# A change to a kernel

A Trainium2 kernel in Tile. Each change is traced through the code before it is run; then its result is given, and at the end why.

## The inputs

From the reference program:

~~~python
D_MODEL = 1024
BATCH = 1
SEQ = 1024
DEPTH = 1
GRID_W = 64
N_HEADS = 8
HEAD_DIM = 64
ATTN_WIDTH = N_HEADS * HEAD_DIM
CONV_WIDTH = D_MODEL // 2
CONV_K = 3
WIN_ROWS_MAX = 8
WIN_COLS = 16
Q_COL_BLOCK = 16
KEY_COL_SPAN = 32
D_FF = 4 * D_MODEL
EPS = 1e-6
NEG_INF = -1e30
PROJ_SPLITS = [ATTN_WIDTH, ATTN_WIDTH, ATTN_WIDTH, CONV_WIDTH, CONV_WIDTH, CONV_WIDTH, D_MODEL]
PROJ_WIDTH = 3 * ATTN_WIDTH + 3 * CONV_WIDTH + 2 * D_MODEL
kernel_name = "hybrid_natten2d_shortconv_gated_encoder"
_drawn_inputs = setup_inputs
def setup_inputs(seed: int = 0) -> dict:
    key = jax.random.key(seed)
    ks = jax.random.split(key, 16)
    f32 = jnp.float32
    def nrm(k, shape, scale):
        return jax.random.normal(k, shape, f32) * scale
    return {
        "x": nrm(ks[0], (BATCH, SEQ, D_MODEL), 1.0),
        "norm1_g": 1.0 + nrm(ks[1], (DEPTH, D_MODEL), 0.02),
        "w_in": nrm(ks[2], (DEPTH, D_MODEL, PROJ_WIDTH), D_MODEL ** -0.5),
        "q_norm_g": 1.0 + nrm(ks[3], (DEPTH, HEAD_DIM), 0.02),
        "k_norm_g": 1.0 + nrm(ks[4], (DEPTH, HEAD_DIM), 0.02),
        "rpb": nrm(ks[5], (DEPTH, N_HEADS, 2 * WIN_ROWS_MAX - 1, 2 * WIN_COLS - 1), 0.5),
        "conv_w": nrm(ks[6], (DEPTH, CONV_K, CONV_WIDTH), CONV_K ** -0.5),
        "w_attn_branch": nrm(ks[7], (DEPTH, ATTN_WIDTH, D_MODEL), ATTN_WIDTH ** -0.5),
        "w_conv_branch": nrm(ks[8], (DEPTH, CONV_WIDTH, D_MODEL), CONV_WIDTH ** -0.5),
        "w_o": nrm(ks[9], (DEPTH, D_MODEL, D_MODEL), D_MODEL ** -0.5),
        "norm2_g": 1.0 + nrm(ks[10], (DEPTH, D_MODEL), 0.02),
        "w_mlp_in": nrm(ks[11], (DEPTH, D_MODEL, D_FF), D_MODEL ** -0.5),
        "w_mlp_out": nrm(ks[12], (DEPTH, D_FF, D_MODEL), D_FF ** -0.5),
    }
def setup_inputs(seed=0):
    import zlib
    import numpy as np
    out = dict(_drawn_inputs(seed))
    spreads = {}
    factors = {'norm1_g': 2.842, 'q_norm_g': 22.906, 'k_norm_g': 28.354, 'norm2_g': 12.19, 'rpb': 34.065}
    for name, (base, spread) in spreads.items():
        noise = np.random.default_rng([zlib.crc32(name.encode()), seed]).standard_normal(out[name].shape)
        drawn = base * np.exp(spread * noise) if base else spread * noise
        out[name] = __import__('jax').numpy.asarray(drawn.astype(out[name].dtype))
    for name, factor in factors.items():
        out[name] = (out[name] * factor).astype(out[name].dtype)
    return out
~~~

## The kernel

This version passes the check below. Parts that the changes do not touch are left out, as marked.

~~~python
from contextlib import ExitStack
from itertools import islice
import numpy as np
import concourse.bass as bass
import concourse.tile as tile
from concourse import mybir
from concourse._compat import with_exitstack
F32 = mybir.dt.float32
F16 = mybir.dt.float16
BF16 = mybir.dt.bfloat16
I32 = mybir.dt.int32
AF = mybir.ActivationFunctionType
OP = mybir.AluOpType
# ... lines 14 to 22 left out
def plan():
# ... lines 24 to 29 left out
    for n in range(8):
        p.append((("S" if n else "G", n), block("w_in", [(3072 + 128 * n, 128), (4096 + 128 * n, 128)], 4)))
        if n % 2 == 0:
            p += branch(n // 2)
    p += [(("O", j), block("w_o", [(512 * j, 512)])) for j in range(2)]
    for q in range(16):
        p.append((("1", q), block("w_1", [(128 * q, 128), (2048 + 128 * q, 128)], 4)))
    for s in range(4):
        p.append((("2", s), [("w_2", 4 * s + k, 2, [(c, 512)]) for c in (0, 512) for k in (0, 2)]))
        p.append((("X", s), [("w_2", 16 + 4 * s + k, 2, [(c, 512)]) for c in (0, 512) for k in (0, 2)]))
    return p
@with_exitstack
def encoder_block(ctx: ExitStack, tc: tile.TileContext, x, weights, cols, gqk, rel, masks, out):
    nc = tc.nc
    V, A, G, T, SP = nc.vector, nc.scalar, nc.gpsimd, nc.tensor, nc.sync
    base = ctx.enter_context(tc.tile_pool(name="base", bufs=1))
    rawp = ctx.enter_context(tc.tile_pool(name="rawp", bufs=5))
    wsp = ctx.enter_context(tc.tile_pool(name="wsp", bufs=2))
    dram = ctx.enter_context(tc.tile_pool(name="dram", bufs=1, space=bass.MemoryType.DRAM))
    psum = ctx.enter_context(tc.tile_pool(name="psum", bufs=2, space=bass.MemoryType.PSUM))
# ... lines 50 to 52 left out
        return psum.tile([128, 512], F32, name="ps_" + tag, tag=tag, bufs=banks[tag])
    def bank16(tag):
        return psum.tile([128, 1024], F16, name="ps16_" + tag, tag=tag, bufs=banks[tag])
# ... lines 56 to 65 left out
            assert kind != "keep"
            a[1] = a[0]
        a[1] += n
        return slice(a[1] - n, a[1])
    def keep(n=1):
        return cols_of("keep", n)
    def tmp(n=1):
        return cols_of("tmp", n)
    def at(c, i, n=1):
        return slice(c.start + i, c.start + i + n)
    def mul(a, b, out=None):
        out = out or tmp(a.stop - a.start)
        V.tensor_tensor(sc[:, out], sc[:, a], sc[:, b], op=OP.mult)
        return out
    def pow2(mx, top, s, inv, floor=True, more=0):
        if floor:
            V.tensor_scalar(sc[:, mx], sc[:, mx], 1e-30, None, op0=OP.max)
            yield
        V.tensor_scalar(sci[:, inv], sci[:, mx], EXP, None, op0=OP.bitwise_and)
        yield
        V.tensor_scalar(sci[:, s], sci[:, inv], -1.0, float((254 + top) << 23), op0=OP.mult, op1=OP.add)
        V.tensor_scalar(sci[:, inv], sci[:, inv], 1.0, float(-(top + more) * (1 << 23)), op0=OP.mult, op1=OP.add)
        yield
    fg, bg = [], []
    WAIT = "w"
    def advance(g):
        try:
            return next(g) or True
        except StopIteration:
            return False
    def step(n=1):
        for _ in range(n):
            for g in list(fg):
                if not advance(g):
                    fg.remove(g)
    def tick(n=1):
        for _ in range(n):
            i = 0
            while i < len(bg):
                r = advance(bg[i])
                if not r:
                    bg.pop(i)
                elif r == WAIT and side[0]:
# ... lines 109 to 114 stand in the diff
    def flush():
        forced[0] = True
        while bg:
# ... lines 118 to 124 stand in the diff
            yield WAIT
    def built(*chs):
        forced[0] = True
        while not all(ch.split for ch in chs):
            tick()
            step()
        forced[0] = False
    ones, turn = base.tile([128, 132], BF16, name="ones"), [0]
    V.memset(ones, 1.0)
    def ones_col():
        turn[0] = (turn[0] + 1) % 4
        return ones[:, 128 + turn[0]:129 + turn[0]]
    def all_sum(a, out, bk, floor, lag=1):
        T.matmul(bk[:, 0:1], ones[:, 0:128], a, start=True, stop=True)
        yield
        yield from apart(units[0], lag)
        V.tensor_scalar(sc[:, out], bk[:, 0:1], floor, None, op0=OP.max)
        yield
    def unit(mms, post=None, steps=0, ticks=0):
        for ps, l, r, a, b in mms:
            T.matmul(ps, l, r, start=a, stop=b)
        units[0] += 1
        work[0] += len(mms) * mms[0][0].shape[-1]
        settle()
        if post:
            late.append(post)
        for i in range(max(steps, ticks)):
            if i < steps:
                step()
            if i < ticks:
                tick()
    def settle():
        while late:
            late.pop(0)()
    wpool = {"ws": wsp}
    loads, loaded, done, vhome, held, limit = [], [0], [0], [], [0], [10 ** 6]
    def load_into(t, ch, p):
        m = ch.widths[p][0] * ch.widths[p][1]
        SP.dma_start(t, bass.AP(tensor=weights.tensor, offset=weights.offset + ch.offs[p], ap=[[m, 128], [1, m]]))
    def load_upto(n):
        while loaded[0] < min(n - held[0], limit[0], len(loads)):
            ch, p = loads[loaded[0]]
            loaded[0] += 1
            t = rawp.tile([128, 1024], F32, name="raw")
            load_into(t[:, :ch.widths[p][0] * ch.widths[p][1]], ch, p)
            ch.raw.append(t)
    class Chunk:
        def __init__(self, kind, widths, tag, rows, half, more):
            self.kind, self.bank = kind, {"V": "o", "Q": "o", "K": "s", "C": "d"}.get(kind)
            self.tag, self.rows, self.widths, self.more = tag, rows, widths, more
            self.offs = []
            self.raw, self.ready, self.half = [], more > 0, half
            self.split = False
        def prep(self):
            n = len(self.widths)
            nk = sum(k for k, _ in self.widths)
            rm, a, b, s = (cols_of("prep", i) for i in (nk, 1, 1, 1))
            self.inv = keep()
            tot = sum(k * w for k, w in self.widths)
            if self.kind in "QKCG" or self.half:
                self.parts = vhome[0][:, 1] if self.half else wsp.tile([128, 2, tot], F16, name="w16_ws", tag="ws")
                for p, (k, w) in enumerate(self.widths):
                    while len(self.raw) <= p:
# ... lines 188 to 193 stand in the diff
                V.tensor_tensor(c, sc[:, a], sc[:, gm2], op=OP.mult)
                if not self.half:
                    yield from apart(units[0], 2 if self.kind == "Q" else 3)
                yield from all_sum(c, b, bank(self.bank) if self.bank else anybank(), 1e-36, not self.half)
                yield from pow2_half(b, 14, s, self.inv, more=self.more)
            else:
                yield from self.largest(rm, a, b)
                yield from pow2(b, 14, s, self.inv, False, more=self.more)
            V.tensor_scalar(sc[:, rm], sc[:, self.rows], sc[:, s], None, op0=OP.mult)
            yield
            while done[0] < self.first or self.tag not in wpool:
                yield WAIT
            if self.half is not None:
                if not self.half:
                    vhome.append(wsp.tile([128, 2, 2, tot], F16, name="w16_v", tag="ws"))
                self.parts = vhome[0][:, self.half]
            elif self.kind not in "QKCG":
                self.parts = wpool[self.tag].tile([128, 2, tot], F16, name="w16_" + self.tag, tag=self.tag)
            f = o = 0
            todo = []
            for p, (k, w) in enumerate(self.widths):
                todo.append((p, [(i * w, w, rm.start + o + i) for i in range(k)], f))
                f += k * w
                o += k
            prev = None
            for it in todo + [None]:
                if prev:
                    p, parts, f = prev
                    for o, m, c in parts:
                        hi, lo = (self.parts[:, w, f + o:f + o + m] for w in range(2))
                        V.scalar_tensor_tensor(lo, self.raw[p][:, o:o + m], sc[:, c:c + 1], hi,
# ... lines 225 to 233 stand in the diff
                prev = it
                self.split = it is None
                yield
        def largest(self, rm, a, b):
            o = 0
            for p, (k, w) in enumerate(self.widths):
                while len(self.raw) <= p:
# ... lines 241 to 246 stand in the diff
                yield WAIT
            mul(rm, self.rows, rm)
            yield
            V.tensor_reduce(sc[:, a], sc[:, rm], axis=AX, op=OP.max, apply_absolute_value=True)
            c = ones_col()
            V.tensor_copy(c, sc[:, a])
            if self.kind != "V":
                yield from apart(units[0], 3 if self.kind != "O" else 1 + (self is cO[1]))
            yield from all_sum(c, b, bank(self.bank) if self.bank else anybank(), 1e-30, self.kind != "V")
    def push(*chunks):
        for ch in chunks:
            bg.append(ch.prep())
    rowsA, rowsB, rowsM = keep(4), keep(4), keep(8)
    consts = keep(28)
    g1, g2, gm2 = at(consts, 0, 8), at(consts, 20, 8), keep()
    rows = {"A": lambda j: rowsA, "B": lambda j: rowsB, "O": lambda j: rowsM}
    chunks, offset = {}, 0
    for (kind, j), pieces in plan():
        ch = chunks[kind, j] = Chunk(kind, [(nk, sum(n for _, n in cs)) for _, _, nk, cs in pieces],
                                     {"A": "wa", "B": "wb"}.get(kind, "ws"), rows.get(kind, lambda j: g1)(j),
                                     j if kind == "V" else None, 9 if kind in "VQKCGS" else 0)
        ch.first = len(loads)
        for p, (k, w) in enumerate(ch.widths):
            ch.offs.append(offset)
            if kind != "X" and (kind, j) != ("1", 0) and (kind, j, p) != ("1", 1, 1):
                loads.append((ch, p))
            offset += 128 * k * w
    cG, cS = chunks["G", 0], {n: chunks["S", n] for n in range(1, 8)}
    cV, cConv, cA, cB, cO, c1, c2, c2x = ([chunks[k, j] for j in range(n)] for k, n in
                                              (("V", 2), ("C", 4), ("A", 4), ("B", 4), ("O", 2),
                                               ("1", 16), ("2", 4), ("X", 4)))
    cQ, cK = chunks["Q", 0], chunks["K", 0]
    cG.bank = cA[0].bank = cB[0].bank = "d"
    pqk, pln = ExitStack(), ExitStack()
    wqk = pqk.enter_context(tc.tile_pool(name="pqk", bufs=2, side="right"))
    w1p = pln.enter_context(tc.tile_pool(name="pln", bufs=2, side="right"))
    xt = base.tile([128, 8, D], F32, name="xt", tag="Q")
    u16 = base.tile([128, 4, 2, D], F16, name="u16", tag="K")
    def load_x(b):
        SP.dma_start(xt[:, b], x[b * 128:(b + 1) * 128, :])
    gq = wqk.tile([128, 2, HD], F32, name="gq", bufs=1)
    warm = tmp()
    V.memset(sc[:, warm], 1.0)
# ... lines 290 to 305 left out
    V.tensor_scalar(ident, idi, 0.0, None, op0=OP.is_equal)
    UT = base.tile([128, 2, 8, S], F16, name="uT", tag="U")
    VT = base.tile([128, 8, 2, 512], F16, name="vT", tag="V")
# ... lines 309 to 314 left out
        yield from pow2(m, top, s, inv, floor=False)
# ... lines 316 to 339 left out
    def norm(xin, sq, u, y):
        ss = tmp()
        A.activation(sq, xin, AF.Square, accum_out=sc[:, ss])
        yield
        yield from rstd(ss, D, y, 9)
        A.activation(u[:, 0], xin, AF.Copy, scale=sc[:, y])
        yield
        V.scalar_tensor_tensor(u[:, 1], xin, sc[:, y], u[:, 0], op0=OP.mult, op1=OP.subtract)
    def ln_trans(u16, b, dst):
        for s in range(2):
# ... lines 350 to 354 left out
            if s == 0:
                A.activation(o, i, AF.Copy)
# ... lines 357 to 364 left out
    def tok_mms(ps, act, b, ch, nk, w, c, n=512):
        return group(ps, [(act(sa, k)[:, b * 128:(b + 1) * 128], ch.parts[:, sw, k * w + c:k * w + c + n])
                          for k in range(nk) for sa, sw in PASSES])
    def ch_mms(ps, act, half, ch, nk, w, c):
        return group(ps, [(ch.parts[:, sw, k * w + c:k * w + c + 128], act(sa, k)[:, half * 512:half * 512 + 512])
# ... lines 370 to 378 left out
    def sforms():
        for mark, n, split in SFORM:
            yield from apart(mark, 0)
            pair = xt[:, n:n + 5:4]
            if not split:
                assert turned[0] >= n + 5
                for b in (n, n + 4):
                    A.activation(xt[:, b], xt[:, b], AF.Copy, scale=sc[:, at(ys, b)])
                z = [xt[:, b, c:c + 512] for b in (n, n + 4) for c in (0, 512)]
                for o, a, b, op in ((3, 2, 3, OP.subtract), (2, 0, 2, OP.subtract),
                                    (0, 3, 0, OP.subtract), (1, 1, 0, OP.add)):
# ... lines 390 to 394 left out
            A.activation(v4[:, :, :, 0], f, AF.Copy)
            yield
            V.tensor_tensor(v4[:, :, :, 1], f, v4[:, :, :, 0], op=OP.subtract)
            fg.append(sform_store(n, v))
    def sform_store(n, v):
        yield from apart(units[0], 1)
        A.dma_start(GS[:, n], v)
        formed[0] = n + 1
    def ln_step(b, n=1):
        for _ in range(n):
            advance(ln[b])
# ... lines 406 to 410 left out
    def v_unit(b, j, steps, ticks):
        ps = bank("ds"[b % 2])
        n, c = (512, 0) if j is None else (256, 256 * j)
        def post():
            hi, lo = (VT[:, b, s, c:c + n] for s in range(2))
            A.activation(hi, ps[:, :n], AF.Copy, scale=2.0 ** -20)
            V.scalar_tensor_tensor(lo, ps[:, :n], 2.0 ** -20, hi, op0=OP.mult, op1=OP.subtract)
# ... lines 418 to 422 left out
    tick()
    ln_step(1)
    tick(3)
    ln_step(0)
    ln_step(1)
    tick(4)
# ... lines 429 to 437 left out
    tick(2)
# ... lines 439 to 442 left out
    tick(1)
    v_unit(1, 0, 0, 0)
    tick(7)
# ... lines 446 to 448 left out
    tick(2)
    ln_step(3, 5)
    fg.append(qk_gain())
    fg.append(sforms())
    for p in range(11):
# ... lines 454 to 456 left out
        if p == 1:
            step()
            tick(2)
        elif p and p < 6:
            v_unit(p % 3, p // 3, 1, 2)
        elif p > 5:
# ... lines 463 to 484 left out
    def qk_vec(ps, inv, kind, res):
        qs = wqk.tile([128, 512], F32, name="qs", bufs=3)
        sq = wqk.tile([128, 512], F32, name="sq", bufs=1)
        A.activation(qs, ps, AF.Copy, scale=sc[:, inv])
# ... lines 489 to 505 left out
        A.activation(t[:, :, 0], q4, AF.Copy)
        yield
        V.tensor_tensor(t[:, :, 1], q4, t[:, :, 0], op=OP.subtract)
        res.append(t)
    q16 = {}
    todo = [("q", b) for b in range(8)] + [("k", b) for b in range(8)]
    def finish_qk(n):
        kind, b = todo[n]
        while not q16[n]:
            step()
        dst = QD.rearrange("p a e w t -> p (a e w) t") if kind == "q" else KD
        SP.dma_start_transpose(dst[:, :, b * 128:(b + 1) * 128], q16.pop(n)[0].rearrange("p h w r d -> p (h w r d)"))
    for n, (kind, b) in enumerate(todo):
# ... lines 519 to 523 left out
        def post(ps=ps, kind=kind, n=n, ch=ch):
            fg.append(qk_vec(ps, ch.inv, kind, q16[n]))
        unit(tok_mms(ps, actU, b, ch, 8, 512, 0), post, 4, 6 if 4 < n < 8 else 3)
        if n == 3:
            forced[0] = True
            while formed[0] < 4:
                step()
            forced[0] = False
# ... lines 532 to 537 left out
            wbias = pbias.enter_context(tc.tile_pool(name="pbias", bufs=2))
            mk = wbias.tile([128, 2, 384], BF16, name="mk", bufs=1)
            SP.dma_start(mk, masks)
            cneg, cinv = keep(), keep()
            V.tensor_scalar(sc[:, cneg], sc[:, isgq], -(2.0 ** -15), None, op0=OP.mult)
            V.tensor_scalar(sc[:, cinv], sc[:, sgq], 2.0 ** 15, None, op0=OP.mult)
            bias = {0: bias_load(0)}
        if n >= 3:
            finish_qk(n - 3)
        if n in (5, 6):
            bias_make(*bias[0], n - 5)
        if b == 7:
            flush()
    settle()
    conv_ready = {}
    def conv_start(j):
        ch = cConv[j]
        ch.cwj = cols_of("prep", 3)
        V.tensor_scalar(sc[:, ch.cwj], sc[:, at(consts, 8 + 3 * j, 3)], sc[:, ch.inv], None, op0=OP.mult)
    conv_start(0)
    push(cConv[1])
    first = [bank("o"), bank("o")]
    for half in range(2):
        unit(ch_mms(first[half], actU, half, cConv[0], 8, 384, 0), None, 8, 4)
        finish_qk(13 + half)
    while not q16[15]:
        step()
    settle()
    finish_qk(15)
    settle()
    drain()
    pqk.close()
    p2 = ExitStack()
    w2p = p2.enter_context(tc.tile_pool(name="p2", bufs=2))
    def perm(t, half=None):
        v = t.rearrange("p (r b c) -> p b r c", r=16, b=8)
        return v if half is None else v[:, 4 * half:4 * half + 4]
    def conv_post(j, g, half, ps, d):
        ch = cConv[j]
        p3 = ps.rearrange("p (b r c) -> p b r c", b=4, r=16)
        if g == 0:
            if half == 0:
                d["z"] = w2p.tile([128, S + 2], F32, name="z", bufs=1)
# ... lines 581 to 590 stand in the diff
            return
        while not d.get("taps"):
# ... lines 593 to 617 stand in the diff
        yield from pow2_half(m, 14, s, inv)
# ... lines 619 to 626 stand in the diff
            G.tensor_tensor(bl[:, b:b + 2], pv[:, b:b + 2], bh[:, b:b + 2], op=OP.subtract)
    def conv_mms(first):
        for j in range(4):
            if j:
                flush()
                conv_start(j)
            if 0 < j < 3:
                push(cConv[j + 1])
            elif j == 3:
                side[0] = True
                push(cG, cA[0], cB[0])
            d = {}
            for g in range(3):
                for half in range(2):
                    if j == 0 and g == 0:
                        ps = first[half]
                    else:
                        ps = bank("d")
                        yield from ch_mms(ps, actU, half, cConv[j], 8, 384, 128 * g)
                    conv_q.append(conv_post(j, g, half, ps, d))
    conv_q, conv_live, conv_tail = [], [], []
    for k in range(4):
# ... lines 649 to 661 stand in the diff
    st, obank = {}, {}
    def rng(i):
        lo, hi = max(i - 1, 0), min(i + 1, 7)
        return lo, hi - lo + 1
    def at_qk(s):
        p, i, e = steps[s]
        lo, nb = rng(i)
        ps = bank("s")
        for w in range(2):
            T.matmul(ps[:, :nb * 128], QD[:, p, e, w, i * 128:(i + 1) * 128],
                     KD[:, 2 * p + e, lo * 128:(lo + nb) * 128], start=w == 0, stop=w == 1)
        st[s] = {"ps": ps, "n": nb * 128}
    def at_max(s):
        p, i, e = steps[s]
        d = st[s]
        t, m = bias[p]
        if 0 < i < 7:
            bm = m[:, e]
        else:
            bm = (t[:, e, 1:3] if i == 0 else t[:, e, 0:2]).rearrange("p b k -> p (b k)")
        z = d["z"] = w2p.tile([128, 384], F32, name="sz", bufs=5)
        d["mx"] = tmp()
        V.tensor_tensor_reduce(z[:, :d["n"]], d["ps"][:, :d["n"]], bm, sc[:, cneg], 3.0e38, OP.add, OP.min,
                               accum_out=sc[:, d["mx"]])
    def at_exp(s):
        d = st[s]
        if s % 2 == 0:
            d["sums"] = tmp(2)
        d["sm"] = at(st[s - s % 2]["sums"], s % 2)
        z = d["z"][:, :d["n"]]
        A.activation(z, z, AF.Exp, scale=-1.0, bias=sc[:, d["mx"]], accum_out=sc[:, d["sm"]])
    def at_recip(s):
        r = tmp(2)
        V.reciprocal(sc[:, r], sc[:, st[s]["sums"]])
        V.tensor_scalar(sc[:, r], sc[:, r], 2.0 ** 14, None, op0=OP.mult)
        st[s]["r"], st[s + 1]["r"] = at(r, 0), at(r, 1)
    def at_hi(s):
        d = st[s]
        n, e = d["n"], s % 2
        P = d["P"] = w2p.tile([128, 1536], F16, name="P16", bufs=3) if e == 0 else st[s - 1]["P"]
        d["hi"], d["lo"] = (P[:, (2 * e + w) * n:(2 * e + w + 1) * n] for w in range(2))
        A.activation(d["hi"], d["z"][:, :n], AF.Copy, scale=sc[:, d["r"]])
    def at_lo(s):
        d = st[s]
        V.scalar_tensor_tensor(d["lo"], d["z"][:, :d["n"]], sc[:, d["r"]], d["hi"], op0=OP.mult, op1=OP.subtract)
    def at_turn(s):
        d = st[s]
        PT = d["PT"] = w2p.tile([128, 12, 128], F16, name="PT", bufs=4)
        SP.dma_start_transpose(PT[:, :4 * d["n"] // 128], d["P"][:, :4 * d["n"]])
    def at_pv(s):
        p, i, _ = steps[s]
        lo, nb = rng(i)
        if i % 4 == 0:
            obank[p, i // 4] = bank("o")
        O = obank[p, i // 4]
        seq = [(k, sp, sv) for k in range(nb) for sp, sv in PASSES]
        for n, (k, sp, sv) in enumerate(seq):
            for e in range(2):
                hd = (2 * p + e) * HD
                T.matmul(O[64 * e:64 * e + 64, (i % 4) * 128:(i % 4 + 1) * 128],
                         VT[:, lo + k, sv, hd:hd + HD], st[s]["PT"][:, (2 * e + sp) * nb + k],
# ... lines 723 to 747 stand in the diff
        if ok(1):
            at_max(k - 1)
        if ok(4):
            at_hi(k - 4)
        if k % 2 and ok(3):
            at_recip(k - 3)
        if ok(5):
            at_lo(k - 5)
        if k % 2 == 0 and ok(6):
            at_turn(k - 6)
        if ok(1):
# ... lines 759 to 775 stand in the diff
    built(cG)
    p2.close()
    pbias.close()
    p3 = ExitStack()
    wpool["wa"] = wpool["wb"] = p3.enter_context(tc.tile_pool(name="wab", bufs=2))
    w3p = p3.enter_context(tc.tile_pool(name="p3", bufs=2))
    M = (base.tile([128, 8, S], F16, name="mH", tag="K"), base.tile([128, 8, S], F16, name="mL", tag="V"))
    actA = lambda s, k: QD[:, k, 0, s]
    actB = lambda s, k: BT[:, s, k]
    s4T = w3p.tile([128, 2, 4, 512], F16, name="s4T", bufs=1)
    free = lambda o: (lambda s: QD[:, o + s, 1].rearrange("p w t -> p (w t)").rearrange("p (k t) -> p k t", k=4))
    FORM = [lambda s: UT[:, s, 0:4, 0:512], lambda s: UT[:, s, 4:8, 0:512], lambda s: UT[:, s, 0:4, 512:1024],
            lambda s: UT[:, s, 4:8, 512:1024], free(0), free(2), lambda s: s4T[:, s]]
    actS = lambda f, s, k: FORM[f](s)[:, k]
    def turn_s(i, f):
        for n in range(4):
            for s in range(2):
                SP.dma_start_transpose(FORM[f](s)[:, :, 128 * n:128 * n + 128], GS[:, n, (3, 0, 2, 1)[i], s])
    for i, f in ((1, 4), (2, 5), (3, 6)):
        turn_s(i, f)
    def sum_of(sm):
        b, a = cols_of("prep", 1), ones_col()
        V.tensor_reduce(sc[:, b], sc[:, sm], axis=AX, op=OP.add)
        V.tensor_copy(a, sc[:, b])
        return a, work[0]
    def scale_of(am, more, n=3):
        a, mark = am
        yield from apart(mark, n * 6144, work)
        b, s, inv = cols_of("prep", 1), cols_of("prep", 1), keep()
        yield from all_sum(a, b, anybank(), 1e-36)
        yield from pow2_half(b, 14, s, inv, more)
        return s, inv
    def rows_scaled(ch, g):
        for i in range(2):
            while len(ch.raw) <= i:
                yield WAIT
            for k in range(4):
                v = ch.raw[i].rearrange("p (n k c) -> p k n c", n=2, k=4)[:, k]
                A.activation(v, v, AF.Copy, scale=sc[:, at(g, 4 * i + k)])
            yield
    def forms_sum(ch, t, gap):
        sm = cols_of("prep", 2)
        for i in range(2):
            while len(ch.raw) <= i:
                yield WAIT
# ... lines 821 to 827 left out
        ch.sum = sum_of(sm)
        yield
    def parts(todo, s, then):
        prev = None
        for n, it in enumerate(todo + [None]):
            if prev:
                o, w = prev
                V.scalar_tensor_tensor(o(1), w, sc[:, s], o(0), op0=OP.mult, op1=OP.subtract)
                then(n - 1)
            if it:
                o, w = it
                A.activation(o(0), w, AF.Copy, scale=sc[:, s])
            prev = it
            yield
    def forms_split(ch, t, s, P):
        def then(n):
            if n == 1 and ch is not c1[0]:
# ... lines 845 to 848 left out
        yield from parts([((lambda i, a=a, b=b: P[:, a:b, i]), w) for a, b, w in todo], s, then)
    def prep_s(n):
# ... lines 851 to 854 left out
        s, ch.inv = yield from scale_of(ch.sum, 9, 2)
        while done[0] < ch.first:
            yield WAIT
# ... lines 858 to 861 left out
    def seven(P, act, c0, c1, posts, steps, ticks, order=(1, 6, 5, 4, 2, 7, 3)):
        ps = {}
        at_w = P if callable(P) else lambda w, i, k: P[:, w, i, k * 128:k * 128 + 128]
        for i in order:
            f, w = SEVEN[i]
            ps[i] = anybank()[:, c0:c1]
            post = posts.get(i)
            unit(group(ps[i], [(at_w(w, sw, k), act(f, sa, k)[:, c0:c1])
                               for k in range(4) for sw, sa in PASSES]),
                 post and (lambda post=post: post(ps)), steps, ticks)
    def m_split(n, m, s):
        A.activation(M[0][:, n], m, AF.Copy, scale=sc[:, s])
        yield
        V.scalar_tensor_tensor(M[1][:, n], m, sc[:, s], M[0][:, n], op0=OP.mult, op1=OP.subtract)
# ... lines 876 to 881 left out
    def gate_units(n, tail=None):
        sg = w3p.tile([128, 4, 512], F32, name="sg")
        z = [sg[:, i] for i in range(4)]
        if n == 0:
            for g in range(2):
                for half in range(2):
                    ps = anybank()
                    unit(ch_mms(ps, actU, half, cG, 8, 256, 128 * g),
                         lambda ps=ps, g=g, half=half: A.activation(z[2 * half + g], ps, AF.Sigmoid,
                                                                    scale=sc[:, cG.inv]), 3, 4)
            return sg
        def post7(ps):
            V.tensor_tensor(z[2], ps[7], z[1], op=OP.add)
            V.tensor_tensor(z[1], ps[5], z[1], op=OP.subtract)
            V.tensor_tensor(z[3], ps[5], z[2], op=OP.subtract)
            V.tensor_tensor(z[2], ps[4], z[2], op=OP.add)
            if tail:
                A.activation(sg[:, 2:], sg[:, 2:], AF.Sigmoid, scale=sc[:, cS[n].inv])
                tail(sg, 1)
        def post3(ps):
            V.tensor_tensor(z[1], ps[3], z[1], op=OP.add)
            c = 2 if tail else 4
            A.activation(sg[:, :c], sg[:, :c], AF.Sigmoid, scale=sc[:, cS[n].inv])
            if tail:
                tail(sg, 0)
        seven(cS[n].P, actS, 0, 512, {
            1: lambda ps: A.activation(z[0], ps[1], AF.Copy),
# ... lines 909 to 920 left out
    for n in range(8):
        built(cG if n == 0 else cS[n])
        if n < 7:
            bg.append(prep_s(n + 1))
        m = w3p.tile([128, 2, 512], F32, name="m", bufs=1)
        mf = m.rearrange("p a t -> p (a t)")
        if n < 7:
# ... lines 928 to 938 left out
            late.append(lambda n=n, mf=mf: fg.append(m_done(n, mf)))
        else:
            push(cO[0])
            tick(4)
            y = w3p.tile([128, 4, 512], F32, name="gsum", bufs=1)
            branch_units(n, lambda g, half, ps, iv: A.activation(y[:, 2 * half + g], ps, AF.Copy, scale=iv))
# ... lines 945 to 957 left out
            fg.append(bound())
            def last(sg, half):
# ... lines 960 to 963 left out
                A.activation(M[0][:, 7, t], m[:, half], AF.Copy, scale=sc[:, s7])
                V.scalar_tensor_tensor(M[1][:, 7, t], m[:, half], sc[:, s7], M[0][:, 7, t],
                                       op0=OP.mult, op1=OP.subtract)
            gate_units(7, last)
            u2T = base.tile([128, 4, 2, 4, 512], F16, name="u2T", tag="U")
            c1[0].raw = [u2T[:, 3, i].rearrange("p k t -> p (k t)").bitcast(F32) for i in range(2)]
            for i in range(2):
                load_into(c1[0].raw[i], c1[0], i)
# ... lines 972 to 975 left out
            load_into(r21, c1[1], 1)
# ... lines 977 to 979 left out
    side[0] = False
# ... lines 981 to 988 left out
    def sums(f, sub):
        z = [f[:, i] for i in range(7)]
        for o, a, b, op in ((5, 0, 2, OP.subtract), (2, 2, 3, OP.subtract), (4, 2, 0, OP.subtract), (6, 1, 4, OP.add)):
# ... lines 992 to 998 left out
    def row_scale(col, n=1):
        y = tmp(n)
        for _ in rstd(at(ssq, col, n), D, y, 9):
            pass
        return y
    def normal(b, y):
        A.activation(fv[0][:, 2 * (b // 4):2 * (b // 4) + 2].rearrange("p a t -> p (a t)"), X1[:, b], AF.Copy,
                     scale=sc[:, y])
# ... lines 1007 to 1020 left out
    def high(n, part):
        for a, b, v in pieces(n, part):
            A.activation(v[:, :, 0], fv[0][:, a:b], AF.Copy)
    def low(n, part):
        for a, b, v in pieces(n, part):
            V.tensor_tensor(v[:, :, 1], fv[0][:, a:b], v[:, :, 0], op=OP.subtract)
# ... lines 1027 to 1029 left out
    def form_sums():
        for _ in sums(fv[0], V):
# ... lines 1032 to 1035 left out
    def gate(i):
        while pe_done[0] < i - 2:
            yield
    def need(i):
        while i not in ready:
            assert bg
            forced[0] = True
            tick()
            step()
        forced[0] = False
    P1 = {}
    def sums1(q):
        ch = c1[q]
# ... lines 1049 to 1052 left out
        elif q % 2 == 0:
# ... lines 1054 to 1059 left out
    def prep1(q):
        ch = c1[q]
        s, ch.inv = yield from scale_of(ch.sum, 9, 1)
# ... lines 1063 to 1071 left out
    limit[0] = c1[2].first
    def prep_m():
        ch = c1[1]
        while not ch.raw:
            yield WAIT
# ... lines 1077 to 1082 left out
        ch.sum = sum_of(sm)
        yield
        s, ch.inv = yield from scale_of(ch.sum, 9, 1)
        scaled.append(s)
    def forms_m():
        (w11, w12), (w21, w22) = ([c1[1].raw[i].rearrange("p (n m) -> p n m", n=2)[:, j] for j in range(2)]
                                  for i in range(2))
        s = scaled[0]
        three = [rawp.tile([128, 1024], F32, name="raw").bitcast(F16).rearrange("p (f i c) -> p f i c", f=2, i=2)
                 for _ in range(3)]
        spare.extend(three[:2])
        two = three[2]
        held[0], limit[0] = 3, c1[2].first + 1
# ... lines 1096 to 1106 left out
        def hi(f):
            A.activation(place(f, 0), k4(src[f]), AF.Copy, scale=sc[:, s])
        def lo(f):
            V.scalar_tensor_tensor(place(f, 1), k4(src[f]), sc[:, s], place(f, 0), op0=OP.mult, op1=OP.subtract)
        def add(o, a, b):
            V.tensor_tensor(o, a, b, op=OP.add)
        hi(0), hi(2), hi(1), lo(0), add(w11, w11, w12), lo(2)
# ... lines 1114 to 1116 left out
        add(w22, w22, w11), lo(1), hi(5), add(w21, w21, w22), hi(6)
# ... lines 1118 to 1120 left out
        hi(3), hi(4)
# ... lines 1122 to 1126 left out
        held[0], limit[0] = 1, c1[3].first
# ... lines 1128 to 1130 left out
    def proj(b, half, acts=None, mms=None):
# ... lines 1132 to 1138 left out
        else:
            mms.append((mm, fin))
    def wait(n):
        for _ in range(n):
# ... lines 1143 to 1146 left out
    bg.extend([first1(), prep_m()])
    side[0] = True
# ... lines 1149 to 1172 left out
    g1, tk = do(advance, chain), do(tick)
    tail(0, 1, do(tick, 14))
    assert 0 in ready
    tail(4, 1, sq(0), do(tick, 10))
# ... lines 1177 to 1180 left out
    tail(2, 1, do(high, 0, 1), sq(5), do(low, 0, 0), do(begin, 1), do(low, 0, 1))
    tail(6, 1, sq(2), form_sums, do(high, 1, 0))
    y = []
    tail(3, 0, sq(6), do(low, 1, 0), lambda: y.append(row_scale(4, 2)), do(high, 1, 1),
         lambda: (normal(2, at(y[0], 0)), normal(6, at(y[0], 1))), do(low, 1, 1))
    tail(7, 0, sq(3, 0), form_sums, do(high, 2, 0), do(high, 2, 1))
    tail(3, 1, sq(7, 0), do(low, 2, 0), g1, do(low, 2, 1))
    side[0] = False
    tail(7, 1, sq(3, 1), g1, lambda: normal(3, row3(3)), g1)
    fv[1] = wsp.tile([128, 7, 2, 512], F16, name="v16", tag="ws")
    def last_pair():
# ... lines 1192 to 1197 left out
        low(3, 0)
        yield from wait(3)
        bg.append(sums1(2))
        bg.extend(prep1(q) for q in range(2, 16))
        yield from wait(6)
        low(3, 1)
        limit[0] = 10 ** 6
        load_upto(done[0] + 5)
    fg.append(last_pair())
    pe_done[0] = 0
    AS, live = {}, set()
    c1w = c1
    bsum, R = [keep(4 if i else 5) for i in range(4)], [(keep(), keep()) for _ in range(4)]
    r_ready = [False] * 4
    def h_done(q, c0=0, c1=512, wait1=0, wait2=0):
        f = AS[q] if c1 < 512 else AS.pop(q)
        v = f[:, :, c0:c1]
        yield from wait(wait1)
        A.activation(v[:, 0:4], v[:, 0:4], AF.Relu)
        yield
        A.activation(v[:, 0:4], v[:, 0:4], AF.Square, scale=sc[:, c1w[q].inv],
                     accum_out=sc[:, at(bsum[q // 4], 4 if c1 < 512 else q % 4)])
        yield
        yield from wait(wait2)
        if q > 1:
            yield from sums(v, G)
        else:
            for _ in sums(v, V):
                pass
        if c1 < 512:
            return
        SP.dma_start(HS[q // 4][:, :, q % 4], f)
        live.remove(q)
        if q % 4 == 3:
            m = tmp()
            V.tensor_reduce(sc[:, m], sc[:, bsum[q // 4]], axis=AX, op=OP.max)
            yield
            yield from pow2(m, 14, *R[q // 4])
            r_ready[q // 4] = True
    def quad(q, c0=0, c1=512):
        need(q)
        if c0 == 0:
            while q - 2 in live:
                step()
            live.add(q)
            AS[q] = w4p.tile([128, 7, 512], F32, name="as", tag="as")
        ps = {}
        z = [AS[q][:, i, c0:c1] for i in range(7)]
        if q == 2:
            z[4:6] = extra
        def post6(ps):
            V.tensor_tensor(z[5], ps[6], z[4], op=OP.add)
            if c0:
                post5(ps)
        def post5(ps):
            V.tensor_tensor(z[1], ps[5], z[5], op=OP.subtract)
        def post7(ps):
            V.tensor_tensor(z[6], ps[7], z[5], op=OP.add)
            V.tensor_tensor(z[2], ps[4], z[6], op=OP.add)
            V.tensor_tensor(z[3], ps[5], z[6], op=OP.subtract)
        def post3(ps):
            V.tensor_tensor(z[1], ps[3], z[1], op=OP.add)
# ... lines 1260 to 1266 stand in the diff
            2: lambda ps: V.tensor_tensor(z[0], ps[2], z[4], op=OP.add),
            7: post7, 3: post3}, 2 if c1 == 512 else 3, 5, (1, 2, 5, 4, 6, 7, 3) if c0 else (1, 6, 5, 4, 2, 7, 3))
    def whole(q):
        quad(q)
        pe_done[0] = q + 1
    quad(0, 0, 256)
    quad(1, 0, 256)
    while pair_done[0] < 4:
        step()
    quad(0, 256, 512)
    pe_done[0] = 1
    quad(1, 256, 512)
    pe_done[0] = 2
    held[0] = 0
    for q in range(2, 14):
        whole(q)
    OPS, X2 = {}, {}
    later = {}
    def w2x_load(s):
        pool = later["pool"] if s == 1 else wsp
        X2[s] = pool.tile([128, 4, 1024], F32, name="w2x", tag="w2x" if s == 1 else "ws", bufs=1 if s == 1 else 2)
        for i in range(4):
            load_into(X2[s][:, i], c2x[s], i)
    def h_load(n):
        s, f = n // 7, ORDER[n % 7][0]
        later["h", n] = later["hf"][:, n % 4]
        SP.dma_start(later["h", n], HS[s][:, f])
    ORDER = ((0, "w11"), (4, "t2"), (1, "w21"), (5, "t3"), (2, "t1"), (3, "t4"), (6, "w22"))
    def prep2(s):
        raw, x2 = c2[s].raw, X2[s]
        w11, w12 = raw[0:2], raw[2:4]
        w21, w22 = [x2[:, i] for i in range(2)], [x2[:, i] for i in range(2, 4)]
        while not r_ready[s]:
            yield
        Rs, iR = R[s]
        sm = cols_of("prep", 6)
        if s == 0:
            yield from gate(16)
            OPS[16] = TAGS[16 % 3][0].tile([128, 2, 2, 2048], F16, name="ops", tag=TAGS[16 % 3][1])
            j = OPS[16][:, 0, 0].bitcast(BF16)
        else:
            j = later["junk"]
        for i in range(4):
            A.activation(j[:, :1024], raw[i], AF.Square, scale=sc[:, iR], accum_out=sc[:, at(sm, i)])
            yield
        for i in range(2):
            A.activation(j, x2[:, 2 * i:2 * i + 2].rearrange("p a c -> p (a c)"), AF.Square, scale=sc[:, iR],
# ... lines 1314 to 1331 left out
        for o, (f, name) in enumerate(ORDER):
# ... lines 1333 to 1339 left out
            while ("h", n) not in later:
# ... lines 1341 to 1343 left out
            hf = later.pop(("h", n)).rearrange("p k t -> p (k t)")
            A.activation(P[:, 1, 0], hf, AF.Copy, scale=sc[:, Rs])
            yield
            V.scalar_tensor_tensor(P[:, 1, 1], hf, sc[:, Rs], P[:, 1, 0], op0=OP.mult, op1=OP.subtract)
            w = {"w11": w11, "t1": w11, "t3": w12, "w21": w21, "w22": w22}.get(name) or [T2[:, i] for i in range(2)]
            for i2 in range(2):
                A.activation(P[:, 0, 0, 1024 * i2:1024 * i2 + 1024], w[i2], AF.Copy, scale=sc[:, fw])
            yield
            for i2 in range(2):
                sl = slice(1024 * i2, 1024 * i2 + 1024)
                V.scalar_tensor_tensor(P[:, 0, 1, sl], w[i2], sc[:, fw], P[:, 0, 0, sl], op0=OP.mult, op1=OP.subtract)
# ... lines 1355 to 1360 left out
            elif name == "t2":
# ... lines 1362 to 1364 left out
            elif name == "t3":
# ... lines 1366 to 1368 left out
            elif name == "t1":
                done[0] += 4
                load_upto(done[0] + 5)
                if s < 3:
                    w2x_load(s + 1)
                    bg.append(prep2(s + 1))
# ... lines 1375 to 1382 left out
    bg.append(first2())
    bg.append(prep2(0))
# ... lines 1385 to 1390 left out
    while live:
# ... lines 1392 to 1402 left out
    def combine(j, o):
# ... lines 1404 to 1407 left out
        elif o == 1:
            V.tensor_tensor(a6, a6, a1, op=OP.add)
            yield
            G.tensor_tensor(x12, x12, a6, op=OP.subtract)
        else:
            V.tensor_tensor(a7, a7, a6, op=OP.add)
            yield
            G.tensor_tensor(x22, x22, a7, op=OP.subtract)
# ... lines 1416 to 1418 left out
    for n in range(28):
        s, o = n // 7, n % 7
        need(16 + n)
        P = OPS.pop(16 + n)
        inv = c2[s].inv
        for j in range(4):
            bk = anybank()
            for c, m in ((0, 256), (256, 256)) if n == 27 and j == 3 else ((0, 512),):
                ps = bk[:, c:c + m]
                def post(ps=ps, j=j, o=o, s=s, c=c, m=m, inv=inv):
                    if o in SUM:
                        t = acc[SUM[o]][:, j]
                        if s == 0:
                            A.activation(t, ps, AF.Copy, scale=sc[:, inv])
                        else:
                            V.scalar_tensor_tensor(t, ps, sc[:, inv], t, op0=OP.mult, op1=OP.add)
                        if s == 3:
                            fg.append(combine(j, o))
                        return
                    before = {2: 0, 4: 3, 5: 3, 6: 1}[o]
                    while s == 3 and (j, before) not in combined:
# ... lines 1440 to 1466 left out
def kernel(x, norm1_g, w_in, q_norm_g, k_norm_g, rpb, conv_w, w_attn_branch, w_conv_branch, w_o,
# ... lines 1468 to 1475 left out
    arrays["weights"] = np.concatenate([
        np.concatenate([a[w][0][128 * k0:128 * (k0 + nk), c:c + n].reshape(nk, 128, n).transpose(1, 0, 2)
                        .reshape((128, nk, n) if kind not in "1S" else (128, nk * n, 1)) for c, n in cs],
                       2 if kind not in "1S" else 1).reshape(-1) for (kind, _), pieces in plan() for w, k0, nk, cs in pieces])
# ... lines 1480 to 1503 left out
~~~

## The check

Each version is built for the chip and then run in the instruction-level simulator with its race detector on. The run must end, and the outputs must be finite and agree with the reference within bounds. A version can fail by a data race, a semaphore race, a deadlock, NaN or inf, wrong values, a read of memory that it has not written, or a refusal by the build. The simulator fills memory that was never written with NaN and refuses most reads of bytes that still belong to an earlier tile. Tile gives a tile its slot at its first write; tiles of one tag take their slots in the order in which the code first writes them, while other ready work may be reordered; a deadlock over slots is found when the kernel is built.

## Change 1, to the kernel above

~~~diff
--- before.py
+++ after.py
@@ -109,6 +109,23 @@
                     i += 1
                 else:
                     break
+    debt = [0, 0]
+    def spend(v=0, a=0):
+        debt[0] += v
+        debt[1] += a
+    def fill():
+        i = 0
+        while i < len(bg):
+            r = advance(bg[i])
+            if not r:
+                bg.pop(i)
+            elif r != WAIT:
+                return True
+            elif not side[0]:
+                return False
+            else:
+                i += 1
+        return False
     def drain():
         while fg:
             step()
@@ -118,7 +135,7 @@
             tick()
             step()
         forced[0] = False
-    late, units, forced, side, splitting = [], [0], [False], [False], [False]
+    late, units, forced, side = [], [0], [False], [False]
     work = [0]
     def apart(mark, n=3, of=units):
         while of[0] < mark + n and not forced[0]:
@@ -188,6 +205,7 @@
                         yield WAIT
                     A.activation(self.parts[:, 1, :k * w].bitcast(BF16), self.raw[p][:, :k * w], AF.Square,
                                  accum_out=sc[:, at(rm, p)])
+                    spend(0, 400 + k * w * 7 // 8)
                     yield
                 V.tensor_reduce(sc[:, a], sc[:, at(rm, 0, n)], axis=AX, op=OP.add)
                 c = ones_col()
@@ -225,9 +243,10 @@
                                                op0=OP.mult, op1=OP.subtract)
                     done[0] += 1
                     load_upto(done[0] + 5)
-                splitting[0] = True
+                    spend(sum(m + 180 for _, m, _ in parts), 0)
                 if it:
                     p, parts, f = it
+                    spend(0, sum(m * 7 // 8 + 200 for _, m, _ in parts))
                     for o, m, c in parts:
                         A.activation(self.parts[:, 0, f + o:f + o + m], self.raw[p][:, o:o + m], AF.Copy,
                                      scale=sc[:, c:c + 1])
@@ -241,6 +260,7 @@
                     yield WAIT
                 V.tensor_reduce(sc[:, at(rm, o, k)], self.raw[p][:, :k * w].rearrange("p (k w) -> p k w", k=k),
                                 axis=AX, op=OP.max, apply_absolute_value=True)
+                spend(k * w + 180)
                 o += k
                 yield
             while not self.ready:
@@ -581,10 +601,12 @@
                 G.memset(d["z"][:, 0:1], 0.0)
                 G.memset(d["z"][:, S + 1:S + 2], 0.0)
             A.activation(perm(d["z"][:, 1:S + 1], half), p3, AF.Copy, scale=sc[:, ch.inv])
+            spend(0, 700)
             return
         if g == 1:
             zn = perm(d["z"][:, 1:S + 1], half)
             V.tensor_tensor(zn, p3, zn, op=OP.mult)
+            spend(700)
             if half == 1:
                 d["cv"] = w2p.tile([128, S], F32, name="cv", bufs=1)
                 conv_tail.append(conv_taps(ch, d))
@@ -593,25 +615,30 @@
             yield
         cv = d["cv"]
         V.tensor_tensor(perm(cv, half), p3, perm(cv, half), op=OP.mult)
+        spend(700)
         if half == 1:
             conv_tail.append(conv_split(j, cv))
     def conv_taps(ch, d):
         z, cv, c = d["z"], d["cv"], ch.cwj
         A.activation(cv, z[:, 0:S], AF.Copy, scale=sc[:, at(c, 0)])
+        spend(0, 1100)
         yield
         yield
         V.scalar_tensor_tensor(cv, z[:, 1:S + 1], sc[:, at(c, 1)], cv, op0=OP.mult, op1=OP.add)
+        spend(1200)
         yield
         G.tensor_scalar(z[:, 2:], z[:, 2:], sc[:, at(c, 2)], 1.0, op0=OP.mult, op1=OP.mult)
         yield
         for c in range(0, S, 256):
             G.tensor_tensor(cv[:, c:c + 256], cv[:, c:c + 256], z[:, c + 2:c + 258], op=OP.add)
+        yield
         yield
         d["taps"] = True
     def conv_split(j, cv):
         ch = cConv[j]
         m, s, inv = tmp(), tmp(), tmp()
         A.activation(BT[:, 1, j].bitcast(BF16), cv, AF.Square, accum_out=sc[:, m])
+        spend(0, 1250)
         yield
         V.tensor_scalar(sc[:, m], sc[:, m], 1e-36, None, op0=OP.max)
         yield
@@ -619,8 +646,10 @@
         mul(inv, ch.inv, at(rowsB, j))
         G.tensor_scalar(cv, cv, sc[:, s], 1.0, op0=OP.mult, op1=OP.mult)
         yield
+        yield
         bh, bl = (BT[:, w, j].rearrange("p (b r c) -> p b r c", b=8, r=16) for w in range(2))
         A.activation(bh, perm(cv), AF.Copy)
+        spend(0, 1100)
         yield
         pv = perm(cv)
         for b in range(0, 8, 2):
@@ -649,13 +678,16 @@
         V.tensor_scalar(sc[:, at(rowsA, k)], sc[:, cV[k // 2].inv], 2.0 ** 20, None, op0=OP.mult)
     for ch in cA:
         ch.ready = True
+    SPAN = 2250
+    def room():
+        return max(debt) < SPAN
     def conv_step(n):
         conv_live.extend(conv_q)
         conv_q.clear()
         while conv_live and not advance(conv_live[0]):
             conv_live.pop(0)
         for _ in range(n):
-            if conv_tail and not advance(conv_tail[0]):
+            if room() and conv_tail and not advance(conv_tail[0]):
                 conv_tail.pop(0)
     steps = [(p, i, e) for p in range(4) for i in range(8) for e in range(2)]
     N = len(steps)
@@ -723,25 +755,32 @@
                          start=n == 0, stop=n == len(seq) - 1)
         for e in range(2):
             del st[s + e]
-    def at_out(s):
+    def at_out(s, low):
         p, i, _ = steps[s]
         if i % 4 == 3:
             O = obank[p, i // 4]
             half = slice((i // 4) * 512, (i // 4 + 1) * 512)
             hi, lo_ = QD[:, p, 0, 0, half], QD[:, p, 0, 1, half]
-            A.activation(hi, O, AF.Copy, scale=2.0 ** -14)
-            V.scalar_tensor_tensor(lo_, O, 2.0 ** -14, hi, op0=OP.mult, op1=OP.subtract)
+            if not low:
+                A.activation(hi, O, AF.Copy, scale=2.0 ** -14)
+                spend(0, 650)
+            else:
+                V.scalar_tensor_tensor(lo_, O, 2.0 ** -14, hi, op0=OP.mult, op1=OP.subtract)
+                spend(700)
     conv = conv_mms(first)
     def emit(n):
         for ps, l, r, a, b in islice(conv, n):
             T.matmul(ps, l, r, start=a, stop=b)
-    for k in range(N + 15):
+    for k in range(N + 16):
         p, w = k // 16, k % 16
         if p < 3 and w == 3:
             bias[p + 1] = bias_load(p + 1)
         if p < 3 and w in (9, 11):
             bias_make(*bias[p + 1], (w - 9) // 2)
+            spend(600)
         ok = lambda d: 0 <= k - d < N
+        debt[:] = [max(0, v - SPAN) for v in debt]
+        spend(1450, 1400)
         if ok(0):
             at_qk(k)
         emit(4)
@@ -759,17 +798,17 @@
             at_exp(k - 1)
         units[0] += 1
         conv_step(1)
-        splitting[0] = False
-        tick(1)
-        if not splitting[0]:
-            tick(1)
+        for _ in range(3):
+            if not room() or not fill():
+                break
         emit(4 if k % 8 == 0 else 3)
         if k % 2 == 1 and ok(11):
             at_pv(k - 11)
-        if k % 2 == 0 and ok(14):
-            at_out(k - 14)
+        if ok(14 + k % 2):
+            at_out(k - 14 - k % 2, k % 2)
     emit(1000)
     while conv_live or conv_tail or conv_q:
+        debt[:] = [0, 0]
         conv_step(1)
     for ch in cB:
         ch.ready = True
@@ -1260,7 +1299,7 @@
             if q == 0:
                 fg.append(h_done(q, c0, c1, 3, 4 if c0 else 24))
             elif c1 == 512:
-                fg.append(h_done(q, 0, c1, *((2, 6) if q == 1 else ())))
+                fg.append(h_done(q, 0, c1, *((2, 6) if q == 1 else (2, 0) if q == 2 else ())))
         seven(P1[q], actU2, c0, c1, {
             1: lambda ps: A.activation(z[4], ps[1], AF.Copy),
             6: post6, 5: None if c0 else post5,
~~~

### Trace

1. The hunks in order.
   - `debt`, `spend`, `room` and `fill` are Python bookkeeping. `fill` walks `bg`.
   - `splitting` leaves the list of flags.
   - `Chunk.prep` and `largest` gain `spend` calls only.
   - `conv_post`, `conv_taps` and `conv_split` gain `spend` calls. `conv_taps` and `conv_split` each gain one bare `yield`. Buffers concerned: `z` and `cv` (bufs=1), `BT`, PSUM tag `d`, tmp columns of `sc`.
   - `conv_step` advances `conv_tail` only under `room()`.
   - `at_out` becomes a high call and a low call (PSUM tag `o`, `QD`). The loop runs `N + 16` trips.
   - Two ticks become up to three `fill` calls. `debt` is reset in the tail loop.
   - `h_done` for q = 2 gets waits (2, 0).

2. `at_out` indices. N = 4·8·2 = 64, so k runs 0..79. `at_pv` runs at odd k with s = k-11, which is even. The first group is s = 0, 2, 4, 6 at k = 11, 13, 15, 17. The high call is at k = 20 with s = 6, i = 3. The low call is at k = 21: `ok(15)` holds, s = 21-14-1 = 6, `low` = 1. Middle: s = 30 (p = 1, i = 7) has high at k = 44 and low at 45. Last: s = 62 has its matmuls at k = 73, high at 76, low at 77. At k = 78, `ok(14)` tests 64 < 64 and fails; k = 79 tests 64 again and fails. Every group gets both calls once, high first.

3. Could `O` or `hi` change between the two calls? `obank` keeps the handle by key (p, i // 4), and the later group writes a different tile. The low call is an accessor of the old tile, so its release comes after it. Groups open at k = 11, 19 and 27, and the first finishes at 21, so two groups at most are open and the third opens six trips later. The count in `banks` is left out, but `first = [bank("o"), bank("o")]` holds two of that tag at once. The overlap, 19 to 20 before, becomes 19 to 21, inside what two banks carry.

4. Does the split overwrite a query still needed? The writes go to `QD[:, p, 0, 0/1, half]`. `at_qk` reads the block i = 3 of the first half at s = 7, so at k = 7, before k = 20. For the second half the last reads are k = 15 against writes at 28 and 29. The low write goes one trip later, still before the loop ends, and `actA` reads `QD` only afterwards. The engines are ScalarE and VectorE on one bank: the Trainium skill's PSUM page says two engines in the same bank and quadrant collide, reads included. The low op reads `hi`, so it depends on the ScalarE instruction and cannot overlap it.

5. `fill` against `tick`. For a finished generator both pop and look at the next. For `WAIT` with `side[0]` false, `fill` returns False and the caller breaks; with it true it goes to the next chunk. For real work it returns True. Could it spin? Each turn pops, increments or returns, so no. `advance` returns True for a bare yield, and True != "w", so that counts as work.

6. May slower filling leave a convolution chunk unsplit when its matmuls are issued? `conv_mms` calls `flush()` for j = 1, 2, 3 before `conv_start(j)`, and `flush` runs with `forced` until `bg` is empty. So `ch.inv` and `ch.parts` are written in code before use. cG is covered by `built(cG)` after the loop, before `p2.close()`. The chunk cB[0] waits for `ready`, which is set after the loop, as `side[0]` allows. The `ws` slot for cG is first written after `push` at j = 3, when cConv[2]'s matmuls have already been issued.

7. The gated tail. Can taps(j+1) overtake split(j)? `conv_tail` is a list advanced only at index 0, so split(j) ends first. `z` for j+1 is first written in the g = 0 post. `conv_live` is also first-in first-out, and the g = 2 posts of j wait on `d["taps"]`, set after the last `z` read. `cv` for j+1 is first written by the taps' activation, behind split(j)'s last read. One-slot tiles therefore keep their order.

8. Does the delay tie up tag `d`? Taps took six advances and now take seven. Per trip 7 or 8 matmuls are emitted and one half takes 24, about 3.2 trips. From the first g = 2 matmul, the next group's first `d` tile is wanted after about 6.4 trips, near where taps end. A skipped advance moves the posts later in code than the first write of a further `d` tile. Is that a cycle? The post needs its own earlier matmul and `cv`. `cv` needs `z`, `cwj` and earlier GpSimd work, none of it from the blocked matmul. A `d` tile in `flush` is for a chunk sum whose results feed later weights, not these taps. Other ready work may go ahead, so the slot frees. The count of `d` banks is left out.

9. Can `room()` block for ever? Each trip takes 2250 off both entries and adds 1450 and 1400, a net fall of 800 at least. Overshoot past 2250 is one `fill` or one tail step, at most about 1750, so a skipped trip or two follows. Loop tail: `debt[:] = [0, 0]` before each `conv_step`. Posts in one call may add 700 each, yet those empty `conv_live`, and the next pass starts at zero. It ends.

10. Column life. `conv_split` holds tmp columns m, s, inv across its yields, and softmax takes about 3 tmp columns a trip. The extra `yield` there stands after `mul(inv, ...)` and the use of s, so it adds no life. Skips can add a few trips, perhaps ten to fifteen columns. The ring's width is left out; no printed line shows it too small. `cwj` in the prep ring is held one advance longer, while other prep takes are unchanged in number.

11. GpSimd's new neighbours: the added `yield` before `d["taps"] = True` only lets VectorE's product come later. That product depends on the GpSimd adds through `cv`, which is tracked. No operand form is new.

12. `h_done` for q = 2: waits (2, 0) delay Relu two steps. `quad(4)` steps while q = 2 is in `live`, and `wait` is driven by those steps, so it finishes. `extra` replaces only `z[4:6]` in `quad`, and `h_done` reads `v[:, 0:4]` then rewrites the rest by `sums`. `splitting` has no printed use left.

13. Weighing. The riskiest access is the late low read of `O` and `hi`; the line `if ok(14 + k % 2)` pairs it with the same s one trip later, still before the third group. The residual doubts are the unseen tmp ring width and the `d` bank count under skipped tail steps. Neither gives a shown fault, so the forecast is that the outputs agree.

Verdict before the run: it passes the check (chance of passing: 77 in 100).

### Result

The version deadlocked.

~~~text
DeadlockException: Deadlock detected!
Tile ps_d_1920 (needed by I-1921, InstMatmult from kernel.py::773) is waiting for a slot of tag 'd' of pool 'psum' (bufs=3); all of that tag's slots are held by ps_d_1651, ps_d_1714, ps_d_1820.
If the tiles on a line above must be live at the same time, raise bufs= for their tag or give some of them another tag.
  line 1538, in kernel: with tile.TileContext(nc) as tc:
~~~

## Trying a fix

The `T.matmul` in `emit` wants `ps_d_1920`, but `ps_d_1651`, `ps_d_1714` and `ps_d_1820` hold all three banks. Steps 8 and 9 saw the late posts but dismissed the cycle. Likely for j=0, the g=2 halves open in trips 6 and 10, the next g=0 half in 13 and its second in 16. Both g=2 posts wait for `d["taps"]`, now seven advances from trip 7. Two skips fit; a third puts the posts behind the fourth bank's first write. The new `room()` gate causes such skips: 1450 plus a post's 700 leaves 100 of 2250. This repair bounds the lateness. The start of each j>0, before `flush` and a new bank, does so once, at two waiting posts, and leaves the gate elsewhere.

~~~diff
--- before.py
+++ after.py
@@ -658,4 +658,6 @@
         for j in range(4):
             if j:
+                while conv_live or conv_q:
+                    conv_step(1, True)
                 flush()
                 conv_start(j)
@@ -682,5 +684,5 @@
     def room():
         return max(debt) < SPAN
-    def conv_step(n):
+    def conv_step(n, due=False):
         conv_live.extend(conv_q)
         conv_q.clear()
@@ -688,5 +690,5 @@
             conv_live.pop(0)
         for _ in range(n):
-            if room() and conv_tail and not advance(conv_tail[0]):
+            if (due or room()) and conv_tail and not advance(conv_tail[0]):
                 conv_tail.pop(0)
     steps = [(p, i, e) for p in range(4) for i in range(8) for e in range(2)]
~~~

Both g=2 posts now stand in code before the next j opens a bank, so convolution halves hold at most two and a chunk sum can take the third. The new loop ends, since `due` passes the gate and the taps are already queued. Remaining risks are the tmp columns held by a gated `conv_split`, the sums of cG and cA[0] on the same tag late in the loop, and a fault hidden so far, such as in the q = 2 waits. Chance of passing: 76 in 100.

The patched version passed the check.

The pass bears out that bounding the g=2 posts before each new j suffices; the patched version was not run on a chip. It cures the fault for the check. It gives up the gate for those taps and one advance of the newly queued `conv_split`. "Steps 8 and 9 saw the late posts" is wrong of step 9, which asked only whether `room()` recovers. The trips and j=0 remain a recount that no run tested.

## Why change 1 failed

The rule comes from the message and from slots being granted at first write in code order: the reads that free a tag's tiles must not fall behind the write that needs the next slot while they, or what they depend on, wait behind it. Before the change the tail advanced once every trip, in which `emit` issued 7 or 8 matmuls, and that kept the two in step. The message does not show the edge that closes the cycle.

On a chip. The build stops while the instructions are being ordered, so no program exists and nothing reaches a chip.

The trace in hindsight. Step 8 went wrong. It put the seven advances of the taps "near where taps end" against about 6.4 trips, and then closed with "Other ready work may go ahead, so the slot frees". The tiles of a tag are first written in code order, so a blocked one holds back every later one of that tag, the `d` tiles of the chunk sums included. It treated a skipped advance as mere delay and did not count how many the banks allow. Its rate is also a little high: eight matmuls are issued only when k is a multiple of 8, so a half takes about 3.4 trips and the two about 6.7.

Step 9 proved that `room()` recovers, "a skipped trip or two follows", and asked about endless blocking only, while `emit` is not gated. Its bound on the overshoot also leaves out charges that no test of `room()` holds back inside the loop: 700 for a convolution post, 600 for `bias_make`, 650 or 700 for `at_out`, and whatever `flush` spends at the start of a j. The printed lines sufficed for the risk: `emit(4)` unconditional, the advance conditional, `conv_live` head-only, the post waiting on "taps". Step 13 named the `d` bank count under skipped tail steps only as a residual doubt, beside the tmp ring width.

Step 10 is wrong that `cwj` is held one advance longer: its last use, in `G.tensor_scalar`, stands before the added `yield`. Only skipped advances can hold it longer. That is not what the build refused.

To carry over. When a budget test is put on the generator that leads to the release of PSUM tiles, check that the code taking new tiles of that tag is held back by the same test, or that the releasing reads are brought up to date before it takes more than the banks allow; count the tiles first written before the releasing read is written, with one, two or three advances skipped.
